# A change to a kernel

A Trainium2 kernel in Tile for eight cores. Each change is traced through the code before it is run; then its result is given, and at the end why.

## The inputs

From the reference program:

~~~python
D_MODEL = 1024
BATCH = 1
SEQ = 256
DEPTH = 2
D_MIX = D_MODEL
N_MIXERS = 4
D_GROUP = D_MIX // N_MIXERS
HEADS_PER_MIXER = 4
HEAD_DIM = D_GROUP // HEADS_PER_MIXER
POOL_WINDOWS = (2, 4, 8, 16)
CONV_WIDTH = 3
CHUNK = 128
D_FF = 2816
D_IN = D_GROUP * 7
SPLITS = tuple(D_GROUP * i for i in (1, 2, 3, 4, 5, 6))
ALPHA = (2 * DEPTH) ** 0.25
BETA = (8 * DEPTH) ** -0.25
LN_EPS = 1e-5
kernel_name = "hybrid_headgroup_fourier_pool_conv_gmlp_encoder"
_drawn_inputs = setup_float32
def setup_float32(seed: int = 0) -> dict:
    key = jax.random.key(0)
    ks = jax.random.split(key, 24)
    L = DEPTH
    def nrm(k, shape, scale):
        return jax.random.normal(k, shape, jnp.float32) * scale
    return {
        "x": nrm(ks[0], (BATCH, SEQ, D_MODEL), 1.0),
        "ffn1_w_gate": nrm(ks[1], (L, D_MODEL, D_FF), D_MODEL ** -0.5),
        "ffn1_w_up": nrm(ks[2], (L, D_MODEL, D_FF), D_MODEL ** -0.5),
        "ffn1_w_down": nrm(ks[3], (L, D_FF, D_MODEL), BETA * D_FF ** -0.5),
        "ln1_g": 1.0 + nrm(ks[4], (L, D_MODEL), 0.05),
        "ln1_b": nrm(ks[5], (L, D_MODEL), 0.02),
        "mix_w_in": nrm(ks[6], (L, D_MODEL, D_IN), D_MODEL ** -0.5),
        "pool_w": nrm(ks[7], (L, HEADS_PER_MIXER, HEAD_DIM, HEAD_DIM), HEAD_DIM ** -0.5),
        "pool_scale": 1.0 + nrm(ks[8], (L, D_GROUP), 0.1),
        "conv_w": nrm(ks[9], (L, CONV_WIDTH, D_GROUP), CONV_WIDTH ** -0.5),
        "gmlp_ln_g": 1.0 + nrm(ks[10], (L, D_GROUP), 0.05),
        "gmlp_ln_b": nrm(ks[11], (L, D_GROUP), 0.02),
        "gmlp_w_s": nrm(ks[12], (L, HEADS_PER_MIXER, CHUNK, CHUNK), CHUNK ** -0.5),
        "gmlp_b_s": 1.0 + nrm(ks[13], (L, HEADS_PER_MIXER, CHUNK), 0.02),
        "mix_w_out": nrm(ks[14], (L, D_MIX, D_MODEL), BETA * D_MIX ** -0.5),
        "ln2_g": 1.0 + nrm(ks[15], (L, D_MODEL), 0.05),
        "ln2_b": nrm(ks[16], (L, D_MODEL), 0.02),
        "ffn2_w_gate": nrm(ks[17], (L, D_MODEL, D_FF), D_MODEL ** -0.5),
        "ffn2_w_up": nrm(ks[18], (L, D_MODEL, D_FF), D_MODEL ** -0.5),
        "ffn2_w_down": nrm(ks[19], (L, D_FF, D_MODEL), BETA * D_FF ** -0.5),
        "ln3_g": 1.0 + nrm(ks[20], (L, D_MODEL), 0.05),
        "ln3_b": nrm(ks[21], (L, D_MODEL), 0.02),
    }
def setup_float32(seed=0):
    import zlib
    import numpy as np
    out = dict(_drawn_inputs(seed))
    spreads = {}
    factors = {'pool_scale': 10.966, 'gmlp_ln_g': 17.499, 'gmlp_ln_b': 43.366, 'gmlp_b_s': 22.001}
    for name, (base, spread) in spreads.items():
        noise = np.random.default_rng([zlib.crc32(name.encode()), seed]).standard_normal(out[name].shape)
        drawn = base * np.exp(spread * noise) if base else spread * noise
        out[name] = __import__('jax').numpy.asarray(drawn.astype(out[name].dtype))
    for name, factor in factors.items():
        out[name] = (out[name] * factor).astype(out[name].dtype)
    return out
def setup_inputs():
    return {k: jnp.asarray(v).astype(jnp.bfloat16) for k, v in setup_float32(0).items()}
~~~

## The kernel

This version passes the check below. Parts that the changes do not touch are left out, as marked.

~~~python
import numpy as np
import ml_dtypes
from concourse import mybir
import concourse.bass as bass
BF = mybir.dt.bfloat16
F32 = mybir.dt.float32
AF = mybir.ActivationFunctionType
ALU = mybir.AluOpType
ENG = mybir.EngineType
DEPTH = 2
D = 1024
FF = 352
FT = ((0, 128), (128, 128), (256, 96))
ALPHA = (2 * DEPTH) ** 0.25
EPS = 1e-5
GROUP = [list(range(8))]
NB = 6
YSPLIT = {(0, 1): 64, (1, 0): 64, (3, 1): 64, (4, 0): 64, (5, 1): 64}
ZSPLIT = {(1, 0): 64, (4, 0): 64}
def input_shard_spec():
    ax = ("core_a", "core_b", "hbm")
    return {
        "ffn1_w_gate": (None, None, ax),
        "ffn1_w_up": (None, None, ax),
        "ffn1_w_down": (None, ax, None),
        "ffn2_w_gate": (None, None, ax),
        "ffn2_w_up": (None, None, ax),
        "ffn2_w_down": (None, ax, None),
    }
# ... lines 30 to 54 left out
def kernel(tc, ins, outs):
    nc = tc.nc
    V, A, G, PE, SP = nc.vector, nc.scalar, nc.gpsimd, nc.tensor, nc.sync
# ... lines 58 to 71 left out
    LNS = ("ln1", "ln2", "ln3")
    with tc.sbuf_pool(name="w", bufs=1) as wp, tc.sbuf_pool(name="xb", bufs=1) as xp, \
            tc.sbuf_pool(name="tmp", bufs=2) as tp, tc.psum_pool(name="ps", bufs=1) as pp:
        def T(shape, dt, name):
            return wp.tile(shape, dt, name=name)
        def psum(shape, dt, tag, bufs, name):
            return pp.tile(shape, dt, tag=tag, bufs=bufs, name=name)
        def gu_bank(shape, name, dt=F32):
            return psum(shape, dt, "gu", 3, name)
        def misc_bank(shape, name, dt=F32):
            return psum(shape, dt, "misc", 3, name)
        state = {"anchor": None}
        def load(dst, src):
            ins_ = SP.dma_start(out=dst, in_=src)
            if state["anchor"] is not None:
                tc.add_manual_dep(
                    ins_.ins, state["anchor"].ins.name,
                    mybir.DependencyInfo(mybir.DependencyClass.Sync, mybir.DependencyReason.DATA), reason="pace")
            return ins_
        identb = T([128, 128], BF, "identb")
# ... lines 92 to 132 left out
        def mix_loads(l):
# ... lines 134 to 142 left out
            for p, m in enumerate((2, 0, 1, 3)):
                r.append(lambda p=p, m=m: load(wo[l][32 * p:32 * p + 32, :],
                                               wo_d[m:m + 1, bass.ds(pid * 32, 32), :].rearrange("o r d -> (o r) d")))
            return r
# ... lines 147 to 164 left out
        zc = T([128, 258], BF, "zc")
        gbx = T([128, 6, 2, 8], BF, "gbx")
        selx = T([96, 6, 128], BF, "selx")
        corrx = T([128, 6, 128], BF, "corrx")
# ... lines 169 to 198 left out
        late.append((gmb[:], ins["gmlp_ln_b"][None, :, bass.ds(pid * 32, 32)].to_broadcast([128, DEPTH, 32])))
        queue = [lambda d=d: load(*d) for d in late]
        queue += [lambda: load(dseq[:], dft_seq[:, :].rearrange("(t p) c -> p t c", p=128)),
                 lambda: load(band[:], bands[bass.ds(grp, 1), :, :].rearrange("o (t p) c -> p (o t) c", p=128))]
        queue += ml0[8:] + ffn_loads(1)
        f2 = ffn_loads(2)
        queue += f2[:4] + ml1[:2] + f2[4:] + ml1[2:] + ffn_loads(3)
        def pace(anchor, n):
            state["anchor"] = anchor
            for _ in range(n):
                if queue:
                    queue.pop(0)()
# ... lines 211 to 213 left out
        def bufs(shape, dt, nm):
            return [[xp.tile(shape, dt, name=f"{nm}{b}{h}") for h in range(2)] for b in range(NB)]
        def two(shape, dt, nm):
            t = [[xp.tile(shape, dt, name=f"{nm}{b}{h}") for h in range(2)] for b in range(2)]
            return [t[b % 2] for b in range(NB)]
        def cut(t, n):
            return [(t[:, 8 * c:8 * c + 8 * n].rearrange("p (r f) -> p r f", r=8), c, n) for c in range(0, 128, n)]
        ysend, yrecv = two([128, 8 * 128], BF, "ys"), bufs([128, 8 * 128], BF, "yr")
        zsend = two([128, 128], BF, "zs")
        zbuf = bufs([128, 8 * 128], BF, "zr")
        ypieces = {(b, h): (cut(ysend[b][h], YSPLIT.get((b, h), 128)), cut(yrecv[b][h], YSPLIT.get((b, h), 128)))
                   for b in range(NB) for h in range(2)}
        zpieces = {(b, h): cut(zbuf[b][h], ZSPLIT.get((b, h), 128)) for b in range(NB) for h in range(2)}
# ... lines 227 to 229 left out
        osend = [xp.tile([n, 128], BF, name=f"os{i}") for i, (h, c, n) in enumerate(ends)]
        orecv = [xp.tile([n, 8, 128], BF, name=f"or{i}") for i, (h, c, n) in enumerate(ends)]
        esend = [xp.tile([n, 2], F32, name=f"es{i}") for i, (h, c, n) in enumerate(ends)]
        erecv = [xp.tile([n, 8, 2], F32, name=f"er{i}") for i, (h, c, n) in enumerate(ends)]
        shared = [t[:] for g_ in (yrecv, zbuf[:NB - 1], srecv[:NB - 1], [orecv, erecv]) for r in g_ for t in r]
        xt0 = xp.tile([128, 8, 256], BF, name="xt0")
        xres = [[xp.tile([128, 128], BF, name=f"xres{p}{h}") for h in range(2)] for p in range(2)]
        rows = [[xp.tile([128, 128], BF, name=f"rows{p}{h}") for h in range(2)] for p in range(2)]
        rbc = [[xp.tile([128, 128], BF, name=f"rbc{p}{h}") for h in range(2)] for p in range(2)]
        rs = [xp.tile([128, 1], F32, name=f"rs{h}") for h in range(2)]
        rsb = [xp.tile([128, 1], BF, name=f"rsb{h}") for h in range(2)]
        epsv = [xp.tile([128, 1], F32, name=f"epsv{h}") for h in range(2)]
        with tc.collective(replica_groups=GROUP, shared_outs=shared, sems=45) as cc, \
                tc.manual_schedule(engines={ENG.PE, ENG.DVE, ENG.Activation, ENG.Pool}):
            sem_i = [0]
            def exchange(dst, src, **kw):
                s = cc.sems[sem_i[0]]
                sem_i[0] += 1
                inc = cc.remote_dma_broadcast_einops(dst, src, remote_sem=s, **kw)
                cc.wait_inc(s, inc, acquire=[dst])
            def all_gather(dst, src):
                exchange(dst, src, repeat="R p f -> S p R f")
            def all_to_all(dst, src):
                exchange(dst, src, rearrange="R p S f -> S p R f")
            def warm_up(n):
                w = misc_bank([128, 512], "wps")
                for i in range(n):
                    PE.matmul(w[:], warm[:, 0:128], warm[:], start=True, stop=True)
            def initial():
                for h in range(2):
                    for kk in range(0, 8, 4):
                        t = misc_bank([128, 4, 128], "tps", BF)
                        for k in range(4):
                            PE.transpose(t[:, k, :], xn[:, h, (kk + k) * 128:(kk + k + 1) * 128], identb[:])
                        if kk:
                            A.activation(xt0[:, kk:kk + 4, 128 * h:128 * h + 128], t[:], AF.Copy)
                        else:
                            V.tensor_copy(xt0[:, kk:kk + 4, 128 * h:128 * h + 128], t[:])
            def prep_own():
                for h in range(2):
                    V.tensor_copy(xres[1][h][:].rearrange("p (o t) -> p o t", o=1), xt0[:, bass.ds(vpid, 1), 128 * h:128 * h + 128])
                o = misc_bank([128, 12], "ops")
                PE.matmul(o[:], lnr[:], ownsel[:], start=True, stop=True)
                V.tensor_copy(lnown[:], o[:])
            def prep_ln():
                t = gu_bank([128, 96], "tps", BF)
                PE.transpose(t[:], lnr[:], identb[0:96, 0:96])
                tv = t[:].rearrange("p (j q l k) -> p j l q k", j=3, q=2, l=DEPTH)
                for l in range(DEPTH):
                    V.tensor_copy(gbx[:, 3 * l:3 * l + 3, :, :], tv[:, :, l])
                V.tensor_copy(selx[:, 0:5, 2:4], ownsel[:, 0:10].rearrange("p (a q) -> p a q", q=2))
                for q in range(2):
                    V.tensor_copy(own_bc[:, q, :], ownsel[:, 10 + q:11 + q].to_broadcast([96, 128]))
            def prep_corrx():
                for a0, n in ((0, 4), (4, 2)):
                    t = psum([128, 4, 128], F32, "y", 2, "cps")
                    for a in range(n):
                        PE.matmul(t[:, a, :], selx[:, a0 + a, :], lnr[:], start=True, stop=True)
                    A.activation(corrx[:, a0:a0 + n, :], t[:, 0:n, :], AF.Copy)
            def prep_mix_small(l):
                if l:
                    G.tensor_copy(fold[l][0:64, 0:64], fold[0][0:64, 0:64])
                G.tensor_tensor(fold[l][64:128, 64:96], pw[64:128, l, :], psc[64:128, l, :], ALU.mult)
            def prep_mix_conv(l):
                cwf = tp.tile([64, 3], F32, name="cwf")
                G.tensor_copy(cwf[32:64, :], cw[32:64, l, :])
                for k in range(3):
                    G.tensor_scalar(convd[l][32:64, k, 0:32], identb[32:64, 32:64], cwf[32:64, k:k + 1], None, ALU.mult)
            class Fold:
                def __init__(self, l, bank):
                    self.l, self.bank = l, bank
                def t(self, kk):
                    t = self.bank([128, 4, 128], "tps", dt=BF)
                    for k in range(4):
                        PE.transpose(t[:, k, :], wap[self.l][:, kk + k, :], identb[:])
                    self.w = tp.tile([128, 4, 128], BF, name="wapt")
                    A.activation(self.w[:], t[:], AF.Copy)
                def m(self, kk):
                    f = self.bank([128, 4, 96], "fps")
                    for k in range(4):
                        PE.matmul(f[:, k, :], self.w[:, k, :], fold[self.l][:], start=True, stop=True)
                    if self.l == 0 and kk:
                        V.tensor_copy(wn[self.l][:, kk:kk + 4, 0:96], f[:])
                    else:
                        A.activation(wn[self.l][:, kk:kk + 4, 0:96], f[:], AF.Copy)
            def prep_mix_ws(l):
                t = psum([128, 128], BF, "y" if l else "misc", 2 if l else 3, "tps")
                PE.transpose(t[:], wsr[:, l, :], identb[:])
                A.activation(wst[l][:], t[:], AF.Copy)
            def y_bank(shape, name):
                return psum(shape, F32, "y", 2, name)
            def down_send(b, h, lhs, rhs, nk, scale, order, banks, mid=None):
                src, dst = ypieces[b, h]
                ys = [[banks[2 * i + q]([128, 4, n], "yps") for q in range(2)] for i, (_, c, n) in enumerate(src)]
                first = None
                for k, i in order:
                    if mid is not None and k == nk - 1:
                        mid()
                        mid = None
                    _, c, n = src[i]
                    for q in range(2):
                        for d in range(4):
                            m = PE.matmul(ys[i][q][:, d, :], lhs(k, 4 * q + d), rhs(k)[:, c:c + n], start=(k == 0 and d == 0), stop=(k == nk - 1 and d == 3))
                            first = first or m
                for i, (v, c, n) in enumerate(src):
                    V.tensor_scalar(v[:, 0:4, :], ys[i][0][:], scale, None, ALU.mult)
                    A.activation(v[:, 4:8, :], ys[i][1][:], AF.Copy, scale=scale)
                    all_to_all(dst[i][0], v)
                return first
            class Red:
                def __init__(self, b, h, j, l, corr_prev, end=None):
                    self.b, self.h, self.j, self.l, self.cp, self.end = b, h, j, l, corr_prev, end
                    self.c, self.n = (0, 128) if end is None else ends[end][1:]
                def sums(self, send=True, moments=True):
                    b, h, p = self.b, self.h, (self.b + 1) % 2
                    self.z, first = [], None
                    for _, c0, n0 in (zpieces[b, h] if self.end is None else [(None, self.c, self.n)]):
                        z = misc_bank([128, n0], "zps")
                        m = PE.matmul(z[:], identb[:], xres[p][h][:, c0:c0 + n0], start=True, stop=False)
                        first = first or m
                        if self.cp is not None:
                            PE.matmul(z[:], corrx[:, self.cp, :], rows[p][h][:, c0:c0 + n0], start=False, stop=False)
                        ys = [(v, c, n) for v, c, n in ypieces[b, h][1] if c0 <= c < c0 + n0]
                        for v, c, n in ys:
                            for r in range(8):
                                PE.matmul(z[:, c - c0:c - c0 + n], identb[:], v[:, r, :], start=False, stop=(r == 7 and c + n == c0 + n0))
                        self.z.append((z, c0, n0))
                        if self.end is None:
                            A.activation(zsend[b][h][:, c0:c0 + n0], z[:], AF.Copy, scale=lnown[:, self.col():self.col() + 1])
                    self.zb = tp.tile([128, 2, 128], BF, name="zb")
                    if send:
                        self.send()
                    if moments:
                        self.moments()
                    return first
                def col(self):
                    return 4 * self.j + 2 * self.l
                def moments(self):
                    for z, c, n in self.z:
                        A.activation(self.zb[:, 0, c:c + n], z[:], AF.Copy)
                        A.activation(self.zb[:, 1, c:c + n], z[:], AF.Square)
                        if self.end is not None:
                            A.activation(zsend[self.b][self.h][:, c:c + n], z[:], AF.Copy, scale=lnown[:, self.col():self.col() + 1])
                def send(self):
                    b, h = self.b, self.h
                    if self.end is None:
                        for v, c, n in zpieces[b, h]:
                            all_gather(v, zsend[b][h][:, c:c + n])
                def stats(self):
                    b, h, c, n = self.b, self.h, self.c, self.n
                    snd, rcv = (ssend[b][h], srecv[b][h]) if self.end is None else (esend[self.end], erecv[self.end])
                    s = misc_bank([n, 2], "sps")
                    for i in range(2):
                        PE.matmul(s[:, i:i + 1], self.zb[:, i, c:c + n], ones_b[:], start=True, stop=True)
                    V.tensor_copy(snd[:], s[:])
                    all_gather(rcv[:], snd[:])
            def chain_steps(b, h):
                st = tp.tile([128, 2], F32, name="st")
                V.tensor_reduce(st[:], srecv[b][h][:].rearrange("p r s -> p s r"), mybir.AxisListType.X, ALU.add)
                yield
                msq = tp.tile([128, 1], F32, name="msq")
                V.scalar_tensor_tensor(msq[:], st[:, 0:1], st[:, 0:1], epsln[:], ALU.mult, ALU.subtract)
                yield
                var = tp.tile([128, 1], F32, name="var")
                V.tensor_tensor(var[:], st[:, 1:2], msq[:], ALU.subtract)
                G.tensor_tensor(rs[h][:], var[:], mhalf[:], ALU.pow)
                yield
                V.tensor_scalar(lm[h][:, 0:1], st[:, 0:1], -1.0, None, ALU.mult)
                V.tensor_scalar(epsv[h][:], var[:], EPS, None, ALU.mult)
                yield
                V.tensor_tensor(lm[h][:, 1:2], var[:], rs[h][:], ALU.mult)
                V.scalar_tensor_tensor(lm[h][:, 2:3], st[:, 0:1], -1.0, rs[h][:], ALU.mult, ALU.mult)
                V.tensor_copy(rsb[h][:], rs[h][:])
            def run(*gens):
                gens = list(gens)
                while gens:
                    gens = [g for g in gens if next(g, gens) is not gens]
            def chain(b, h):
                run(chain_steps(b, h))
            def chain_bc(b, h):
                p = b % 2
                t = misc_bank([128, 128], "bps")
                first = PE.matmul(t[:], lm[h][:], identb[:], start=True, stop=True)
                A.activation(rows[p][h][:], t[:], AF.Copy)
                t = misc_bank([128, 128], "bps")
                PE.matmul(t[:], rsb[h][:].to_broadcast([128, 128]), identb[:], start=True, stop=True)
                V.tensor_copy(rbc[p][h][:], t[:])
                return first
            def residual(b, h):
                p = b % 2
                V.tensor_tensor(xres[p][h][:], zsend[b][h][:], rbc[p][h][:], ALU.mult)
            class Ffn:
                def __init__(self, b, i):
                    self.b, self.i, self.g, self.ht, self.e = b, i, {}, {}, {}
                def mm(self, h, t, j, ps=None):
                    f0, fn = FT[t]
                    zs = zpieces[self.b - 1, h]
                    ps = range(len(zs)) if ps is None else ps
                    if (h, t) not in self.g:
                        self.g[h, t] = gu_bank([128, 2, 128], "gps")
                    g, w = self.g[h, t], (wgf, wuf)[j][self.i]
                    first = None
                    for i in ps:
                        z, c, n = zs[i]
                        for k in range(8):
                            m = PE.matmul(g[:, j, c:c + n], w[:, k * FF + f0:k * FF + f0 + 128], z[:, k, :], start=(i == 0 and j == 0 and k == 0), stop=False)
                            first = first or m
                    return first
                def gu(self, h, t, ps=None):
                    m = self.mm(h, t, 0, ps)
                    self.mm(h, t, 1, ps)
                    return m
                def corr_mm(self, t, bank=misc_bank):
                    f0 = FT[t][0]
                    c = bank([128, 2, 2], "gbps")
                    for j, w in enumerate((wgf, wuf)):
                        for k in range(8):
                            PE.matmul(c[:, j, :], w[self.i][:, k * FF + f0:k * FF + f0 + 128], gbx[:, self.b - 1, :, k], start=(j == 0 and k == 0), stop=(j == 1 and k == 7))
                    V.tensor_copy(cct[t][:, :, 0:2], c[:])
                def corr_t(self, t0, n):
                    c = psum([128, 2, 2, 128], F32, "y", 2, "cps")
                    for t in range(n):
                        for j in range(2):
                            PE.matmul(c[:, j, t, :], cct[t0 + t][:, j, :], identb[:], start=(t == 0 and j == 0), stop=(t == n - 1 and j == 1))
                    A.activation(corrg[self.b % 2][:, :, 128 * t0:128 * (t0 + n)].rearrange("p j (t c) -> p j t c", c=128), c[:, :, 0:n, :], AF.Copy)
                def prep_corr(self):
                    for t in range(3):
                        self.corr_mm(t)
                    self.corr_t(0, 2)
                    self.corr_t(2, 1)
                def corr(self, h, t):
                    f0, fn = FT[t]
                    p = (self.b - 1) % 2
                    for j in range(2):
                        PE.matmul(self.g[h, t][:, j, :], corrg[self.b % 2][:, j, 128 * t:128 * t + 128], rows[p][h][:], start=False, stop=(j == 1))
                def ep(self, h, t):
                    f0, fn = FT[t]
                    p = (self.b - 1) % 2
                    if h not in self.ht:
                        self.ht[h] = tp.tile([128, 3, 128], BF, name="ht")
                    g = self.g.pop((h, t))
                    tg = tp.tile([128, 128], BF, name=f"tg{t}")
                    tu = tp.tile([128, 128], BF, name=f"tu{t}")
                    sg = tp.tile([128, 128], BF, name=f"sg{t}")
                    V.tensor_tensor(tg[0:fn, :], g[0:fn, 0, :], rbc[p][h][0:fn, :], ALU.mult)
                    A.activation(sg[0:fn, :], tg[0:fn, :], AF.Silu)
                    V.tensor_tensor(tu[0:fn, :], g[0:fn, 1, :], rbc[p][h][0:fn, :], ALU.mult)
                    self.e[t] = (tu, sg)
                def ht_(self, h, t):
                    fn = FT[t][1]
                    tu, sg = self.e.pop(t)
                    V.tensor_tensor(self.ht[h][0:fn, t, :], tu[0:fn, :], sg[0:fn, :], ALU.mult)
                def first_gu(self, h, ks):
                    i = self.i
                    if ks[0] == 0:
                        self.g[h] = [(misc_bank if h else gu_bank)([128, 2, 128], "gps0") for _ in range(3)]
                    for t, (f0, fn) in enumerate(FT):
                        for j in range(2):
                            for k in ks:
                                PE.matmul(self.g[h][t][0:fn, j, :], wg[i][:, k, f0:f0 + fn] if j == 0 else wu[i][:, k, f0:f0 + fn],
                                          xt0[:, k, 128 * h:128 * h + 128], start=(k == 0 and j == 0), stop=(k == 7 and j == 1))
                def first_ep(self, h):
                    ht = tp.tile([128, 3, 128], BF, name="ht")
                    self.ht[h] = ht
                    for t, (f0, fn) in enumerate(FT):
                        sg = tp.tile([128, 128], BF, name=f"sg{t}")
                        g = self.g[h][t]
                        A.activation(sg[0:fn, :], g[0:fn, 0, :], AF.Silu)
                        V.tensor_tensor(ht[0:fn, t, :], g[0:fn, 1, :], sg[0:fn, :], ALU.mult)
                def down(self, h, mid=None):
                    ht, i = self.ht[h], self.i
                    if (self.b, h) in YSPLIT:
                        order, banks = ((0, 0), (0, 1), (1, 0), (2, 0), (1, 1), (2, 1)), (y_bank, y_bank, gu_bank, gu_bank)
                    else:
                        order, banks = ((0, 0), (1, 0), (2, 0)), (y_bank, y_bank)
                    return down_send(self.b, h, lambda k, d: wd[i][0:FT[k][1], k, d * 128:(d + 1) * 128],
                                     lambda k: ht[0:FT[k][1], k, :], 3, 0.5 / ALPHA, order, banks, mid)
                def half(self, h, red, n1, n2, mid=(), pre=None, post=None):
                    mid = list(mid)
                    def between():
                        if mid:
                            mid.pop(0)()
                    split = len(zpieces[self.b - 1, h]) > 1
                    if (h, 0) in self.g:
                        pace(self.mm(h, 0, 1), n1)
                    else:
                        pace(self.gu(h, 0, (0,)), n1)
                        chain(self.b - 1, h)
                    if pre is not None:
                        pre()
                    between()
                    self.gu(h, 1, (0,))
                    if split:
                        self.gu(h, 2, (0,))
                        self.gu(h, 0, (1,))
                    chain_bc(self.b - 1, h)
                    between()
                    if split:
                        self.gu(h, 1, (1,))
                    up = (1,) if split else (0,)
                    if post is not None:
                        post()
                    self.mm(h, 2, 0, up)
                    self.corr(h, 0)
                    self.ep(h, 0)
                    self.corr(h, 1)
                    self.mm(h, 2, 1, up)
                    self.corr(h, 2)
                    self.ep(h, 1)
                    self.ht_(h, 0)
                    if red is not None:
                        red.sums(moments=False)
                    self.ep(h, 2)
                    if red is not None:
                        red.moments()
                    self.ht_(h, 1)
                    self.ht_(h, 2)
                    c1 = None
                    if h == 0:
                        self.mm(1, 0, 0)
                        c1 = chain_steps(self.b - 1, 1)
                        for _ in range(4):
                            next(c1)
                    pace(self.down(h, mid=red.stats if red is not None else None), n2)
                    if c1 is not None:
                        run(c1)
                    residual(self.b - 1, h)
            class Mix:
                def __init__(self, b, l):
                    self.b, self.l, self.n, self.t, self.gbu, self.y, self.yt = b, l, {}, {}, {}, {}, {}
                def projt(self, h):
                    l, z = self.l, zrecv[self.b - 1][h]
                    t = gu_bank([128, 128], "tpp") if h == 0 else psum([128, 128], F32, "y", 2, "tpp")
                    first = None
                    for k in range(8):
                        m = PE.matmul(t[:], wt[l][:, k, :], z[:, k, :], start=(k == 0), stop=False)
                        first = first or m
                    self.t[h] = t
                    return first
                def prep_corr(self, ts=range(4)):
                    l = self.l
                    c = misc_bank([128, 4, 2], "gbps") if ts[0] == 0 else self.cc
                    self.cc = c
                    for t in ts:
                        for k in range(8):
                            w = wt[l][:, k, :] if t == 0 else wnf[l][:, k * 352 + 128 * (t - 1):k * 352 + 128 * t]
                            PE.matmul(c[:, t, :], w, gbx[:, self.b - 1, :, k], start=(t == 0 and k == 0), stop=(t == 3 and k == 7))
                    return c
                def prep_corr_e(self, c):
                    V.tensor_copy(cctm[:, :, 0, 0:2], c[:])
                def prep_corr_t(self):
                    c = misc_bank([128, 4, 128], "cps")
                    for t in range(4):
                        PE.matmul(c[:, t, :], cctm[:, t, 0, :], identb[:], start=(t == 0), stop=(t == 3))
                    A.activation(corrm[:], c[:], AF.Copy)
                def projn(self, h, ks=range(8)):
                    l, z = self.l, zrecv[self.b - 1][h]
                    n = gu_bank([128, 352], "nps") if ks[0] == 0 else self.n[h]
                    first = None
                    for k in ks:
                        m = PE.matmul(n[:], z[:, k, :], wn[l][:, k, :], start=(k == 0), stop=False)
                        first = first or m
                    self.n[h] = n
                    return first
                def ep_mm(self, h):
                    l, p = self.l, (self.b - 1) % 2
                    PE.matmul(self.n[h][:], rows[p][h][:], corrm[:, 128:480], start=False, stop=True)
                    PE.matmul(self.t[h][:], corrm[:, 0:128], rows[p][h][:], start=False, stop=True)
                def ep(self, h):
                    l, p = self.l, (self.b - 1) % 2
                    n, t = self.n.pop(h), self.t.pop(h)
                    bst = tp.tile([128, 6], F32, name="bst")
                    V.bn_stats(bst[:], n[:, 96:352])
                    A.activation(qall[h][:, 32:416].rearrange("p (a c) -> p a c", c=128)[:, :, 0:32],
                                 n[:, 0:96].rearrange("p (a c) -> p a c", c=32), AF.Copy, scale=rs[h][:])
                    tt = tp.tile([128, 128], BF, name=f"tt{h}")
                    mv = tp.tile([128, 2], F32, name="mv")
                    if h:
                        V.tensor_tensor(tt[:], t[:], rbc[p][h][:], ALU.mult)
                    yield
                    V.bn_aggr(mv[:], bst[:])
                    yield
                    ve = tp.tile([128, 1], F32, name="ve")
                    V.tensor_tensor(ve[:], mv[:, 1:2], epsv[h][:], ALU.add)
                    fv = tp.tile([128, 1], F32, name="fv")
                    G.tensor_tensor(fv[:], ve[:], mhalf[:], ALU.pow)
                    yield
                    if not h:
                        V.tensor_tensor(tt[:], t[:], rbc[p][h][:], ALU.mult)
                    hs = tp.tile([64, 128], BF, name="hs")
                    A.activation(hs[32:64, :], tt[64:96, :], AF.Copy)
                    vt = tp.tile([128, 32], F32, name="vt")
                    V.scalar_tensor_tensor(vt[:], n[:, bass.ds(vpid * 32 + 96, 32)], mv[:, 0:1], gmg[:, l, :], ALU.subtract, ALU.mult)
                    yield
                    V.tensor_tensor(zc[32:64, 1 + 128 * h:129 + 128 * h], tt[32:64, :], hs[32:64, :], ALU.mult)
                    V.scalar_tensor_tensor(vn[h][:, 96:128], vt[:], fv[:], gmb[:, l, :], ALU.mult, ALU.add)
                    yield
                    G.memset(tt[32:64, :], 1.0)
                    G.memset(tt[64:96, :], 1.0)
                    self.gbu[h] = tt
                def fill_bank(self, late=False):
                    self.fb = gu_bank([128, 512], "fps2") if late else psum([128, 512], F32, "y", 2, "fps2")
                def fill(self, n):
                    for i in range(n):
                        PE.matmul(self.fb[:], warm[:, 0:128], warm[:], start=True, stop=True)
                def out_a(self, h, s):
                    l = self.l
                    c = slice(128 * h, 128 * h + 128)
                    if s == 0:
                        self.y[h] = misc_bank([128, 128], "yp")
                        PE.matmul(self.y[h][:], e_bs[:], bse[:, l, :], start=True, stop=False)
                    y = self.y[h]
                    PE.matmul(y[:], qall[s][:, 0:128], dseq[:, s, 128 * h:128 * h + 128], start=False, stop=False)
                    PE.matmul(y[:], qall[s][:, 128:256], dseq[:, s, 256 + 128 * h:384 + 128 * h], start=False, stop=False)
                    PE.matmul(y[:], qall[s][:, 224:352], band[:, s, c], start=False, stop=False)
                def out_b(self, h):
                    l, y = self.l, self.y[h]
                    for k in range(3):
                        PE.matmul(y[:], convd[l][:, k, :], zc[:, k + 128 * h:k + 128 * h + 128], start=False, stop=False)
                    PE.matmul(y[:], vn[h][:], wst[l][:], start=False, stop=True)
                    yt = tp.tile([128, 128], BF, name="yt")
                    V.tensor_tensor(yt[:], y[:], self.gbu[h][:], ALU.mult)
                    self.yt[h] = yt
                def down(self, h):
                    l, yt = self.l, self.yt[h]
                    n = len(ypieces[self.b, h][0])
                    return down_send(self.b, h, lambda k, d: wo[l][:, d * 128:(d + 1) * 128], lambda k: yt[:], 1, 1.0 / ALPHA,
                                     [(0, i) for i in range(n)], (gu_bank, misc_bank) if h else (y_bank, y_bank, gu_bank, gu_bank))
            warm_up(5)
            initial()
# ... lines 660 to 663 left out
            f0.first_gu(1, (2, 3))
            f0.first_gu(0, (4, 5))
            f0.first_gu(0, (6, 7))
            f0.first_ep(0)
            f0.first_gu(1, (4, 5))
            f0.first_gu(1, (6, 7))
            f0.first_ep(1)
            f0.down(0)
            prep_mix_small(0)
            prep_own()
            fd = Fold(0, misc_bank)
            fd.t(0)
            f0.down(1)
            fd.m(0)
            prep_ln()
            fd.t(4)
            r0, pend = Red(0, 0, 0, 0, None), Red(0, 1, 0, 0, None)
            mx = Mix(1, 0)
            mx.fill_bank()
            mx.fill(2)
            pace(r0.sums(), 5)
            fd.m(4)
            pend.sums(False)
            r0.stats()
            pend.send()
            mx.prep_corr((0, 1))
            pend.stats()
            cc_ = mx.prep_corr((2, 3))
            b = 1
            for l in range(DEPTH):
                if l:
                    mx = Mix(b, l)
                if l:
                    cc_ = mx.prep_corr()
                pace(mx.projt(0), 1 if l else 9)
                c0, c1 = chain_steps(b - 1, 0), chain_steps(b - 1, 1)
                next(c0)
                mx.prep_corr_e(cc_)
                if l:
                    run(c0)
                else:
                    for g in (c0, c0, c1, c0, c1, c0):
                        next(g, None)
                    run(c0)
                    run(c1)
                mx.prep_corr_t()
                if l:
                    pend.sums()
                    mx.projn(0, range(5))
                    pend.stats()
                    chain_bc(b - 1, 0)
                    mx.projn(0, range(5, 8))
                    mx.fill_bank()
                    mx.ep_mm(0)
                    e0, e1 = mx.ep(0), mx.ep(1)
                    pace(mx.projt(1), 4)
                    c1 = chain_steps(b - 1, 1)
                    for g in (e0, c1, c1, e0, c1, e0, c1, e0):
                        next(g)
                    run(c1)
                    run(e0)
                    mx.projn(1, range(7))
                    chain_bc(b - 1, 1)
                    mx.projn(1, (7,))
                else:
                    prep_mix_conv(0)
                    mx.projn(0)
                    chain_bc(b - 1, 0)
                    prep_mix_ws(0)
                    mx.fill_bank()
                    pace(mx.projt(1), 3)
                    mx.ep_mm(0)
                    e0, e1 = mx.ep(0), mx.ep(1)
                    for _ in range(4):
                        next(e0)
                    pace(mx.projn(1, range(4)), 2)
                    chain_bc(b - 1, 1)
                    mx.projn(1, range(4, 8))
                    run(e0)
                mx.ep_mm(1)
                run(e1)
                mx.out_a(0, 0)
                mx.out_a(1, 0)
                if l:
                    mx.fill(2)
                else:
                    prep_corrx()
                mx.out_a(0, 1)
# ... lines 752 to 758 left out
                f = Ffn(b + 1, 2 * l + 1)
                ra, rb = Red(b, 0, 1, l, l), Red(b, 1, 1, l, l)
                mx.fill_bank(True)
                if l:
                    f.corr_mm(0, y_bank)
                mx.fill(2)
                if not l:
                    f.corr_mm(0, y_bank)
                ra.sums()
                f.corr_mm(1, y_bank)
                rb.sums(False)
                ra.stats()
                rb.send()
                f.corr_mm(2, y_bank)
                b += 1
                pend = None
                prev = DEPTH + l
                blocks = [(2 * l + 1, 2, l)]
                if l + 1 < DEPTH:
                    blocks.append((2 * l + 2, 0, l + 1))
                for n, (i, j, ll) in enumerate(blocks):
                    last = i == 3
                    extra = [] if n else [lambda: f.corr_t(0, 2), lambda: f.corr_t(2, 1)]
                    if len(blocks) > 1 and n == 1:
                        prep_mix_small(l + 1)
                        prep_mix_conv(l + 1)
                        fd = Fold(l + 1, misc_bank)
                        extra = [lambda: fd.t(0), lambda: fd.m(0), lambda: fd.t(4), lambda: (fd.m(4), prep_mix_ws(l + 1))]
                    f.half(0, None, 6 if n else 8, 2, extra[:2], (lambda: pend.sums()) if n else rb.stats, (lambda: pend.stats()) if n else None)
                    f.half(1, Red(b, 0, j, ll, prev, 0 if last else None), 6, 2 - 2 * n, extra[2:])
                    pend = Red(b, 1, j, ll, prev, 1 if last else None)
                    prev = DEPTH * j + ll
                    b += 1
                    if n + 1 < len(blocks):
                        f = Ffn(b, blocks[n + 1][0])
                        f.prep_corr()
            gb_bc = xp.tile([128, 2, 128], F32, name="gb_bc")
            t = misc_bank([128, 2, 128], "tps")
            for q in range(2):
                PE.matmul(t[:, q, :], own_bc[:, q, :], lnr[:], start=(q == 0), stop=(q == 1))
            A.activation(gb_bc[:], t[:], AF.Copy)
            def finish(e):
                h, c, n = ends[e]
                zt = gu_bank([n, 128], "ops")
                PE.matmul(zt[:], zsend[NB - 1][h][:, c:c + n], identb[:], start=True, stop=True)
                yield
                st = tp.tile([128, 2], F32, name="st")
                V.tensor_reduce(st[0:n, :], erecv[e][:].rearrange("p r s -> p s r"), mybir.AxisListType.X, ALU.add)
                yield
                msq = tp.tile([128, 1], F32, name="msq")
                V.scalar_tensor_tensor(msq[0:n, :], st[0:n, 0:1], st[0:n, 0:1], epsln[0:n, :], ALU.mult, ALU.subtract)
                yield
                var = tp.tile([128, 1], F32, name="var")
                V.tensor_tensor(var[0:n, :], st[0:n, 1:2], msq[0:n, :], ALU.subtract)
                rstd = tp.tile([128, 1], F32, name="rstd")
                G.tensor_tensor(rstd[0:n, :], var[0:n, :], mhalf[0:n, :], ALU.pow)
                nm = tp.tile([128, 1], F32, name="nm")
                V.tensor_scalar(nm[0:n, :], st[0:n, 0:1], -1.0, None, ALU.mult)
                yield
                w = tp.tile([128, 128], F32, name="wl")
                V.scalar_tensor_tensor(w[0:n, :], gb_bc[0:n, 0, :], nm[0:n, :], zt[:], ALU.mult, ALU.add)
                yield
                state["last"] = V.scalar_tensor_tensor(osend[e][:], w[0:n, :], rstd[0:n, :], gb_bc[0:n, 1, :], ALU.mult, ALU.add)
            mx.fill_bank()
            run(finish(0))
            mx.fill(3)
            r1, r2 = pend, Red(pend.b, 1, pend.j, pend.l, pend.cp, 2)
            r1.sums()
            r2.sums()
            r1.stats()
            r2.stats()
            all_gather(orecv[0][:], osend[0][:])
            f1, f2 = finish(1), finish(2)
            for f in (f1, f2):
                for _ in range(4):
                    next(f)
            for e, f in ((1, f1), (2, f2)):
                run(f)
                all_gather(orecv[e][:], osend[e][:])
            for e, (h, c, n) in enumerate(ends):
                o = SP.dma_start(out=out[0, 128 * h + c:128 * h + c + n, :], in_=orecv[e][:].rearrange("p r c -> p (r c)"))
                if e == 0:
                    tc.add_manual_dep(o.ins, state["last"].ins.name,
                                      mybir.DependencyInfo(mybir.DependencyClass.Sync, mybir.DependencyReason.DATA), reason="pace")
~~~

## The check

Each version is built for the chip and then run in the instruction-level simulator with its race detector on. The run must end, and the outputs must be finite and agree with the reference within bounds. A version can fail by a data race, a semaphore race, a deadlock, NaN or inf, wrong values, a read of memory that it has not written, or a refusal by the build. The simulator fills memory that was never written with NaN and refuses most reads of bytes that still belong to an earlier tile. Tile gives a tile its slot at its first write; tiles of one tag take their slots in the order in which the code first writes them, while other ready work may be reordered; a deadlock over slots is found when the kernel is built.

## Change 1, to the kernel above

~~~diff
--- before.py
+++ after.py
@@ -340,6 +340,12 @@
                 def __init__(self, b, h, j, l, corr_prev, end=None):
                     self.b, self.h, self.j, self.l, self.cp, self.end = b, h, j, l, corr_prev, end
                     self.c, self.n = (0, 128) if end is None else ends[end][1:]
+                    self.pairs = {}
+                def pair(self):
+                    for v, c, n in ypieces[self.b, self.h][1]:
+                        t = tp.tile([128, 4, n], BF, name=f"pair{n}")
+                        V.tensor_tensor(t[:], v[:, 0:4, :], v[:, 4:8, :], ALU.add)
+                        self.pairs[c] = t
                 def sums(self, send=True, moments=True):
                     b, h, p = self.b, self.h, (self.b + 1) % 2
                     self.z, first = [], None
@@ -351,8 +357,9 @@
                             PE.matmul(z[:], corrx[:, self.cp, :], rows[p][h][:, c0:c0 + n0], start=False, stop=False)
                         ys = [(v, c, n) for v, c, n in ypieces[b, h][1] if c0 <= c < c0 + n0]
                         for v, c, n in ys:
-                            for r in range(8):
-                                PE.matmul(z[:, c - c0:c - c0 + n], identb[:], v[:, r, :], start=False, stop=(r == 7 and c + n == c0 + n0))
+                            v, m = (self.pairs[c], 4) if c in self.pairs else (v, 8)
+                            for r in range(m):
+                                PE.matmul(z[:, c - c0:c - c0 + n], identb[:], v[:, r, :], start=False, stop=(r == m - 1 and c + n == c0 + n0))
                         self.z.append((z, c0, n0))
                         if self.end is None:
                             A.activation(zsend[b][h][:, c0:c0 + n0], z[:], AF.Copy, scale=lnown[:, self.col():self.col() + 1])
@@ -504,7 +511,7 @@
                         order, banks = ((0, 0), (1, 0), (2, 0)), (y_bank, y_bank)
                     return down_send(self.b, h, lambda k, d: wd[i][0:FT[k][1], k, d * 128:(d + 1) * 128],
                                      lambda k: ht[0:FT[k][1], k, :], 3, 0.5 / ALPHA, order, banks, mid)
-                def half(self, h, red, n1, n2, mid=(), pre=None, post=None):
+                def half(self, h, red, n1, n2, mid=(), pre=None, early=None):
                     mid = list(mid)
                     def between():
                         if mid:
@@ -514,21 +521,30 @@
                         pace(self.mm(h, 0, 1), n1)
                     else:
                         pace(self.gu(h, 0, (0,)), n1)
-                        chain(self.b - 1, h)
+                        c0 = chain_steps(self.b - 1, h)
+                        for _ in range(4):
+                            next(c0)
+                        if early is not None:
+                            early.pair()
+                        run(c0)
                     if pre is not None:
                         pre()
                     between()
+                    if early is not None:
+                        early.sums()
                     self.gu(h, 1, (0,))
                     if split:
                         self.gu(h, 2, (0,))
                         self.gu(h, 0, (1,))
                     chain_bc(self.b - 1, h)
+                    if red is not None:
+                        red.pair()
                     between()
                     if split:
                         self.gu(h, 1, (1,))
                     up = (1,) if split else (0,)
-                    if post is not None:
-                        post()
+                    if early is not None:
+                        early.stats()
                     self.mm(h, 2, 0, up)
                     self.corr(h, 0)
                     self.ep(h, 0)
@@ -566,14 +582,14 @@
                         first = first or m
                     self.t[h] = t
                     return first
-                def prep_corr(self, ts=range(4)):
+                def prep_corr(self, ts=range(4), bank=misc_bank):
                     l = self.l
-                    c = misc_bank([128, 4, 2], "gbps") if ts[0] == 0 else self.cc
+                    c = bank([128, 4, 2], "gbps") if ts[0] == 0 else self.cc
                     self.cc = c
                     for t in ts:
                         for k in range(8):
                             w = wt[l][:, k, :] if t == 0 else wnf[l][:, k * 352 + 128 * (t - 1):k * 352 + 128 * t]
-                            PE.matmul(c[:, t, :], w, gbx[:, self.b - 1, :, k], start=(t == 0 and k == 0), stop=(t == 3 and k == 7))
+                            PE.matmul(c[:, t, :], w, gbx[:, self.b - 1, :, k], start=(t == 0 and k == 0), stop=(t == ts[-1] and k == 7 and (len(ts) == 4 or t == 1)))
                     return c
                 def prep_corr_e(self, c):
                     V.tensor_copy(cctm[:, :, 0, 0:2], c[:])
@@ -679,16 +695,16 @@
             fd.t(4)
             r0, pend = Red(0, 0, 0, 0, None), Red(0, 1, 0, 0, None)
             mx = Mix(1, 0)
-            mx.fill_bank()
-            mx.fill(2)
+            mx.prep_corr((0, 2, 3), gu_bank)
             pace(r0.sums(), 5)
             fd.m(4)
             pend.sums(False)
             r0.stats()
             pend.send()
-            mx.prep_corr((0, 1))
+            mx.prep_corr_e(mx.prep_corr((1,)))
             pend.stats()
-            cc_ = mx.prep_corr((2, 3))
+            mx.prep_corr_t()
+            prep_mix_ws(0)
             b = 1
             for l in range(DEPTH):
                 if l:
@@ -698,16 +714,16 @@
                 pace(mx.projt(0), 1 if l else 9)
                 c0, c1 = chain_steps(b - 1, 0), chain_steps(b - 1, 1)
                 next(c0)
-                mx.prep_corr_e(cc_)
                 if l:
+                    mx.prep_corr_e(cc_)
                     run(c0)
                 else:
                     for g in (c0, c0, c1, c0, c1, c0):
                         next(g, None)
                     run(c0)
                     run(c1)
-                mx.prep_corr_t()
                 if l:
+                    mx.prep_corr_t()
                     pend.sums()
                     mx.projn(0, range(5))
                     pend.stats()
@@ -729,7 +745,6 @@
                     prep_mix_conv(0)
                     mx.projn(0)
                     chain_bc(b - 1, 0)
-                    prep_mix_ws(0)
                     mx.fill_bank()
                     pace(mx.projt(1), 3)
                     mx.ep_mm(0)
@@ -784,7 +799,7 @@
                         prep_mix_conv(l + 1)
                         fd = Fold(l + 1, misc_bank)
                         extra = [lambda: fd.t(0), lambda: fd.m(0), lambda: fd.t(4), lambda: (fd.m(4), prep_mix_ws(l + 1))]
-                    f.half(0, None, 6 if n else 8, 2, extra[:2], (lambda: pend.sums()) if n else rb.stats, (lambda: pend.stats()) if n else None)
+                    f.half(0, None, 6 if n else 8, 2, extra[:2], None if n else rb.stats, pend if n else None)
                     f.half(1, Red(b, 0, j, ll, prev, 0 if last else None), 6, 2 - 2 * n, extra[2:])
                     pend = Red(b, 1, j, ll, prev, 1 if last else None)
                     prev = DEPTH * j + ll
~~~

### Trace

1. Hunks in order.
- `Red.pair`: new `tp` tiles, tag `pair{n}`, `[128, 4, n]` bf16, bufs=2; a VectorE add of `v[:, 0:4, :]` and `v[:, 4:8, :]` of `yrecv`.
- `Red.sums`: sums 4 paired slices when `c in self.pairs`; the name `m` is rebound.
- `half`: `post` becomes `early`; the chain is opened by hand; `early.pair/sums/stats` and `red.pair` are placed.
- `prep_corr`: bank parameter, new `stop` condition.
- Prologue: `fill` removed; `prep_corr((0, 2, 3), gu_bank)`, `prep_corr((1,))`, `prep_corr_e`, `prep_corr_t`, `prep_mix_ws(0)` move earlier.
- Layer loop: `prep_corr_e` and `prep_corr_t` kept for l=1 only, `prep_mix_ws(0)` removed; `pend` passed as `early`.

2. Pair slots. Calls in order, with `YSPLIT` applied:
- l=0, n=0: red (2,0), one `pair128`.
- n=1: early (2,1) and red (3,0), one `pair128` each.
- l=1, n=0: b=5 after `b += 1`; red (5,0) with end=0, one `pair128`.
(3,1) and (5,1) are summed with no `pair()` call, so they keep m=8. Each pair tile is read by its `sums` before the next `pair()` is traced, so two slots hold no cycle. Growth is 2 × 4×128×2 = 2 KiB per partition; the total cannot be formed.

3. Are the paired bytes written first? `yrecv[2][0]` is filled by `down(0)` in `half(0)`, with `cc.wait_inc(s, inc, acquire=[dst])` traced there; `red.pair()` comes in `half(1)`. `yrecv[2][1]` is filled at the end of the previous `half(1)`. Both inputs are SBUF from partition 0, the same quadrant, legal for VectorE. The wait now stands in front of a VectorE instruction, but every core's sends for that block are traced earlier, so no cycle arises. Rounding: four pair sums go to bf16 once more, of the order of the rounding already in `ysend`; small.

4. Rebound `m`: `first = first or m` runs before `v, m = ...`, and `m` is reassigned by the next piece's matmul. `pace` still receives an instruction. For end=0: `ys` selects by `c0 <= c < c0 + n0`; the key c=0 is in `pairs`, shape `[128, 4, 128]`, the same column count as `v`. `stop` fires at r=3.

5. `early.sums()` moved after the first `between()`. It reads `xres[1][1]` and `rows[1][1]` (b=2, p=1), written by `residual(1,1)` and `chain_bc(1,1)` in the previous half; the next write of `rows[1][1]` is `chain_bc(3,1)`, later. Misc rotation for n=1, half 0, three slots: `fd.t(0)` tps (0), zps (1), bps (2), bps (0), `fd.m(0)` fps (1), sps (2). Each slot's last reader (copy, `moments`, `rows` copy) is traced before the reuse. The chain has four yields; four `next` then `run` finishes it.

6. Prologue gu rotation. `first_gu(0)` takes three tiles, freed by `first_ep(0)`; `down(1)` for (0,1) takes two; `prep_ln` takes the third; the new `gbps` reuses a `down(1)` slot, evacuated in `down_send`. It is released by `prep_corr_e` before `projt(0)`. `gbx[:, 0]` is written by `prep_ln`, earlier. `wnf` appears to be a flat view of `wn` (352 columns per k); its definition is left out.

7. Which `wn` columns does each t read? t=1: 0:128, holding 0:96 written by `fd.m`; it is issued after `fd.m(4)`. t=2: 128:256; t=3: 256:384 per k, which for k<7 runs 32 columns into `wn[:, k+1, 0:32]`, and for k=7 into padding 2816:2848. Suspicion: t=3 is now issued before `fd.m(4)`. For k=0..2 it reads `wn[:, 1..3, 0:32]`, written by `fd.m(0)`. For k=3..6 it reads `wn[:, 4..7, 0:32]`, whose only printed writer is `V.tensor_copy(wn[self.l][:, kk:kk + 4, 0:96], f[:])` in `fd.m(4)`, traced afterwards. In the passing code `prep_corr((2, 3))` followed `fd.m(4)`. So k=3 reads flat columns 1408:1440 before they are written, unless a left-out line fills them.

8. Could one fill them? `mix_loads` and the setup lines are partly left out. The padding at k=7 needs some writer, which may be a memset of the tail or of the whole tile; this is not shown. On the printed lines there is none for columns 0:96.

9. Consequence if unwritten. Fresh memory holds NaN in the simulator; a refusal comes if the bytes belong to an earlier tile, and `wn` lives in `wp` with bufs=1, allocated once. The stationary columns 96:128 give partitions 96:128 of `c[:, 3, :]` as NaN. `prep_corr_e` copies them to `cctm[96:128, 3, 0, 0:2]`. `prep_corr_t` computes `PE.matmul(c[:, t, :], cctm[:, t, 0, :], identb[:], ...)`, which contracts over partitions: NaN × 0 is NaN, so rows 0:2 of all 128 columns of `corrm[:, 384:512]` become NaN. `ep_mm` reads `corrm[:, 128:480]`, so `n[:, 256:352]` is NaN, then `bn_stats(bst, n[:, 96:352])`, `vn`, `y`, and the output. Unused columns do not confine the damage. With finite contents (zeros) the identity's zeros would mask it and the results would be right.

10. Accumulation bits of `gbps`. Only t=0, k=0 has `start=True`. The Trainium skill, page PSUM — Partial Sum Buffer, states that this clears the bits of the whole bank, and that later groups on disjoint columns overwrite at first write. t=2, 3, 1 use columns 4:6, 6:8, 2:4. Between them `r0.sums`, `fd.m(4)`, `pend.sums`, `stats` start groups in misc banks only; a live gu tile has its own bank. `stop`: for (0,2,3) never true; for (1,) true at k=7; for `range(4)` at t=3, k=7. One closing matmul each.

11. `prep_mix_ws(0)` moved ahead of `pace(mx.projt(0), 9)`. It reads `wsr`; is that load issued? Loads in `queue` are traced only by `pace`; five have been popped by then. The list `late` is mostly left out, so whether `wsr` is among the first five, or loaded directly, cannot be settled from the printed lines. If it is not, `wst[0]` is built from unwritten memory, again NaN or a refused read. Misc slots for cps and tps follow tiles whose readers are traced earlier.

12. Removed `fill_bank`/`fill(2)`: a dummy y tile with no reader; `fill_bank()` is called again before the next `fill`. No exchange is added or removed, so the semaphore count stays as before.

13. Weighing. Slots, bits and semaphores close. The first fault met is t=3, k=3 reading `wn[:, 4, 0:32]` ahead of `fd.m(4)`; the order is fixed by trace order on every schedule. The read itself may be reported as unwritten memory; otherwise the NaN fill spreads through the identity matmul of step 9. Since never-written memory is filled with NaN and no earlier tile owns these bytes, NaN is the forecast, with a refused read second and a pass only if an unseen line initialises all of `wn`.

Verdict before the run: it produces NaN or inf (chance of passing: 24 in 100).

### Result

The version read memory that it had not written, or went out of bounds.

~~~text
concourse.bass_interp.WorkerFailure: Worker process crashed during simulation: 1 (exit code 1), 4 (exit code 1)
Worker 1 raised RuntimeError: Attempt to read data for sbuf tensor wn0_131 (id: 22) accessed memory that's partially uninitialized
(The other workers' errors are in this exception's `raised`, and on stderr.)
~~~

## Trying a fix

Steps 7 and 9 found it: the message's `wn0_131` is likely `wn[0]`, whose columns 0:32 of k=4 are read by t=3, k=3 before `fd.m(4)`. The repair must issue t=3 after `fd.m(4)`; the order `(3, 1)` keeps the closing `stop` on t=1.

~~~diff
--- before.py
+++ after.py
@@ -696,5 +696,5 @@
             r0, pend = Red(0, 0, 0, 0, None), Red(0, 1, 0, 0, None)
             mx = Mix(1, 0)
-            mx.prep_corr((0, 2, 3), gu_bank)
+            mx.prep_corr((0, 2), gu_bank)
             pace(r0.sums(), 5)
             fd.m(4)
@@ -702,5 +702,5 @@
             r0.stats()
             pend.send()
-            mx.prep_corr_e(mx.prep_corr((1,)))
+            mx.prep_corr_e(mx.prep_corr((3, 1)))
             pend.stats()
             mx.prep_corr_t()
~~~

t=0 and t=2 read no column that `fd.m` writes; t=3 and t=1 now follow `fd.m(4)`. Their columns of the bank stay disjoint, and one `stop` remains, at t=1, k=7. No tile, slot or semaphore is added. The risk is a fault hidden so far: `prep_mix_ws(0)` still reads `wsr` nine paced loads earlier than before, and the load's place is left out; the bf16 pair sums add rounding. A pass is more likely. Chance of passing: 77 in 100.

The patched version passed the check.

The passing run confirms that issuing t=3 after `fd.m(4)` removes the fault, and that no other fault stops the check. The word "must" in the try is too strict: any finite write to columns 0:32 of rows 4 to 7 before t=3 would also meet the rule, since the results of those columns are not used; `prep_mix_ws(0)` and the pair sums were not tested alone, nor was the patched version run on a chip. The patch cures the fault. It gives up the early issue of t=3 only. No other printed place needs mending: layer 1 calls `prep_corr` after its `fd.m(4)`. That `wn0_131` is `wn[0]` was a guess at left-out lines.

## Why change 1 failed

The rule that decides the case is the check's: a matmul's read of memory that was not written is refused, whether or not its result is used. The overrun itself stands in the passing kernel too. There `prep_corr((2, 3))` came after `fd.m(4)`, and that position alone protected the columns that the window reaches in the next row.

On a chip (not run) the stray columns end in `corrm[:, 480:512]`, which `ep_mm` does not read. Finite stale bytes would be harmless, while NaN or inf patterns would likely spread through the matmul with `identb`, so the code leaves harm open.

The trace in hindsight. The forecast was right that the version fails and why, but wrong on the manner: it named NaN and ranked the refused read second. Step 7 decided the cause; 1408:1440 and 2816:2848 recount correctly. Step 13 is false in "Since never-written memory is filled with NaN and no earlier tile owns these bytes, NaN is the forecast": the simulator refused the read as partially uninitialized, so the spread in step 9 was never reported. Step 9 opens on the same premise: it takes bytes of an earlier tile as the only ground for a refusal. Steps 7, 8 and 11 rested on left-out lines. The message settles step 8: no unseen line fills all of `wn` before that read. The `wsr` doubt of step 11 is no second fault: the patched version keeps `prep_mix_ws(0)` in the same place and passes.

To carry over. When a matmul on a flat view is moved earlier, compute its window against the row pitch (here 256:384 against 352) and check that the columns it reaches in the next row are written before the new position. Columns whose result is never used still count as read, and the simulator refused this read.
